# A change to a kernel

A Trainium2 kernel in raw Bass. Each change is traced through the code before it is run; then its result is given, and at the end why.

## The inputs

From the reference program:

~~~python
D_MODEL = 1024
BATCH = 1
SEQ = 512
DEPTH = 1
D_MIX = D_MODEL
D_S5 = D_MIX // 2
S5_GROUP = 16
N_S5_GROUPS = D_S5 // S5_GROUP
S5_STATE = 64
D_GDN = D_MIX - D_S5
GDN_HEAD_DIM = 128
N_GDN_HEADS = D_GDN // GDN_HEAD_DIM
CONV_WIDTH = 4
CHUNK = 64
D_IN = D_S5 + 4 * D_GDN + 2 * N_GDN_HEADS
N_EXPERT_GROUPS = 4
EXPERTS_PER_GROUP = 8
N_EXPERTS = N_EXPERT_GROUPS * EXPERTS_PER_GROUP
TOP_K_IN_GROUP = 2
D_EXPERT = D_MODEL // 4
N_MOD = 6
EPS = 1e-6
POOL_WIDTH = D_MODEL // 2
POOL_GROUPS = 4
POOL_GROUP_DIM = POOL_WIDTH // POOL_GROUPS
POOL_WINDOWS = (2, 4, 8, 16)
LRU_WIDTH = D_MODEL
LRU_HEADS = 16
LRU_HEAD_DIM = LRU_WIDTH // LRU_HEADS
RG_C = 8.0
IN_COLS = POOL_WIDTH + 2 * LRU_WIDTH + 2 * D_MODEL
N_GROUPS = 4
EXP_PER_GROUP = 4
N_EXP = N_GROUPS * EXP_PER_GROUP
TOP_K = 2
D_EXPERT_2 = D_MODEL // 2
_drawn_inputs = setup_inputs
def setup_inputs(seed=0):
    out = dict(first_inputs(seed))
    for name, value in second_inputs(seed + 1).items():
        if name != "x":
            out[name + "_2"] = value
    return out
def setup_inputs(seed=0):
    import zlib
    import numpy as np
    out = dict(_drawn_inputs(seed))
    spreads = {}
    factors = {'norm1_g': 4.548,
     'norm2_g': 3.514,
     'lam_re': 200.0,
     'lam_im': 3.611,
     'log_step': 3.437,
     's5_b_re': 6.56,
     's5_b_im': 21.31,
     's5_c_re': 4.607,
     's5_c_im': 21.588,
     'w_glu': 4.769,
     'b_glu': 55.818,
     'gdn_norm_g': 5.109,
     'norm1_g_2': 3.65,
     'pool_scale_2': 4.949,
     'conv_b_2': 2.999,
     'rg_b_r_2': 32.185,
     'rg_b_i_2': 8.0,
     'norm2_g_2': 2.743,
     'router_group_b_2': 5.149,
     'router_expert_b_2': 24.968,
     'norm_f_g_2': 22.9}
    for name, (base, spread) in spreads.items():
        noise = np.random.default_rng([zlib.crc32(name.encode()), seed]).standard_normal(out[name].shape)
        drawn = base * np.exp(spread * noise) if base else spread * noise
        out[name] = jnp.asarray(drawn.astype(out[name].dtype))
    for name, factor in factors.items():
        out[name] = (out[name] * factor).astype(out[name].dtype)
    return out
~~~

## The kernel

This version passes the check below. Parts that the changes do not touch are left out, as marked.

~~~python
from contextlib import ExitStack
import concourse.bass as bass
from concourse import mybir
F32 = mybir.dt.float32
I32 = mybir.dt.int32
U32 = mybir.dt.uint32
ALU = mybir.AluOpType
ACT = mybir.ActivationFunctionType
AX = mybir.AxisListType
P = 128
T = 512
NT = T // P
D = 1024
KD = D // P
HALF = 512
# ... lines 16 to 19 left out
NH = 4
# ... lines 21 to 35 left out
OUT0 = 18
# ... lines 37 to 42 left out
RING = 4
# ... lines 44 to 54 left out
        self.slots, self.early, self.router, self.bias, self.gu, self.dn, self.gate = slots, early, router, bias, gu, dn, gate
# ... lines 56 to 103 left out
class Steps:
    def __init__(self, eng, sem):
        self.eng, self.sem, self.n = eng, sem, 0
# ... lines 107 to 110 left out
    def link(self, ins):
        self.eng.wait_ge(self.sem, self.mark(ins))
# ... lines 113 to 134 left out
class Stream:
    def __init__(self, m, src):
        self.m, self.src, self.stop = m, src, len(src)
    def load(self, sp, lo, hi):
        for n in range(lo, min(hi, self.stop)):
# ... lines 140 to 142 left out
            if n >= RING:
                sp.wait_ge(self.m.w_free[s], self.frees(n - RING))
# ... lines 145 to 150 left out
    def wait(self, pe, n):
        pe.wait_ge(self.m.w_ready[n % RING], self.loads(n))
    def free(self, ins, n):
        ins.then_inc(self.m.w_free[n % RING], 1)
    def wait_used(self, eng, n):
        eng.wait_ge(self.m.w_free[n % RING], self.frees(n))
def modulation_and_norm(nc, m, d, s5):
    with ExitStack() as ctx:
        sem = lambda name: ctx.enter_context(nc.semaphore(name))
# ... lines 160 to 171 left out
        sc = ctx.enter_context(nc.sbuf_tensor("s5_sc", [P, 20, NS5], F32))
# ... lines 173 to 177 left out
        ps = ctx.enter_context(nc.psum_tensor("ada_ps", [P, 4, HALF], F32))
# ... lines 179 to 191 left out
        with nc.Block() as block:
# ... lines 193 to 200 left out
            def _(pool):
                st = Steps(pool, pool_own)
                pool.memset(m.ones[:], 1.0).then_inc(const, 1)
# ... lines 204 to 243 left out
            def _(act):
                st = Steps(act, aown)
                act.dma_start(b_rows, d["b_ada"].rearrange("o (n c) -> (o n) c", c=HALF)).then_inc(rows_ready, 16)
# ... lines 247 to 264 left out
                def fold_out(n):
                    act.wait_ge(folded, n + 1)
                    act.activation(m.mods[:, n * HALF:(n + 1) * HALF], ps[:, 2 + n % 2, :], ACT.Copy).then_inc(out, 1)
                for n in range(NADA):
                    m.stream.wait_used(act, ADA0 + n)
# ... lines 270 to 281 left out
                    if n == 4:
                        act.wait_ge(inverse, 1)
                        act.activation(rstd[:], ms[:], ACT.Sqrt).then_inc(root, 1)
# ... lines 285 to 297 left out
            def _(dve):
# ... lines 299 to 302 left out
                for k in range(KD):
                    dve.tensor_scalar(c_bc[:, k, :], m.ones[:, 0:32], c_act[:, k:k + 1], None, ALU.mult).then_inc(cb_done, 1)
# ... lines 305 to 426 left out
            def _(pe):
# ... lines 428 to 481 left out
                for n in range(NADA):
                    m.stream.wait(pe, ADA0 + n)
                    if n >= 2:
                        pe.wait_ge(ev, n - 1)
                    w = m.ring[:, n % RING, :].rearrange("p (k n) -> p k n", k=KD)
# ... lines 487 to 493 left out
                    m.stream.free(last, ADA0 + n)
# ... lines 495 to 507 left out
                fold_chunk(NADA - 1)
def token_mixer(nc, m, d, s5, g):
    with ExitStack() as ctx:
# ... lines 511 to 517 stand in the diff
        to_rows, rows, bu, rotated, x_out, y_mm, gel, to_ch, ch = \
            (sem(n) for n in ("torows", "rows", "bu", "rot", "x", "ymm", "gel", "toch", "ch"))
        gel_mm, sig, yout = sem("gmm"), sem("sig"), sem("yout")
        angle, waves, act_own = sem("angle"), sem("waves"), sem("aown")
        partial = buf[:, 0, :]
        h4 = lambda ap: ap.rearrange("p (h n) -> p h n", h=NH)
        by_tile = lambda ap, n: ap.rearrange("p (t h n) -> p t h n", t=NT, h=NH)
        free, state = s5.c_pow[:].rearrange("p i r c -> p (i r c)"), s5.x[:]
        qk, cm, vn = by_tile(free[:, 0:1024], CH), free[:, 1024:2048].rearrange("p (b n) -> p b n", b=4), \
            free[:, 1024:2048].rearrange("p (b n) -> p b n", b=2)
        decay = free[:, 1024:1536].rearrange("p (b n) -> p b n", b=2)
        w_t = by_tile(s5.x[:].rearrange("p r n -> p (r n)"), CH)
        cos_at, sin_at = m.big[:, 10240:12288], m.big[:, 12288:14336]
        sq, length = cos_at.rearrange("p (b n) -> p b n", b=4), cos_at[:, 0:HALF]
        k_tail = cos_at.rearrange("p (t n) -> p t n", t=NT)
        xx = sin_at.rearrange("p (t x h n) -> p t x h n", t=NT, x=2, h=NH)
# ... lines 534 to 539 stand in the diff
        tap_sum = lambda n: m.qkv[:, 8 + n % 2, :] if n < 8 else m.qkv[:, n, :]
        o_tok = sin_at[:, 0:1024].rearrange("p (b n) -> p b n", b=2)
        def channels(n, ap=None):
            if ap is None:
# ... lines 544 to 548 left out
        (AD, NAB, SP, G, BETA, GC, EGC, BG, DT, EKT, EA) = (g.col[:, n, :] for n in range(11))
# ... lines 550 to 558 left out
        vp, vn_r, so, s_r, oo, o_ev, o_sq, o_q = (sem(n) for n in ("vp", "vnr", "so", "sr", "oo", "oev", "osq", "oq"))
        orec, oroot, o_n, o_tr, fin = (sem(n) for n in ("orec", "oroot", "on", "otr", "fin"))
        def product_of(eng, n):
            if n % 4 == 3:
                m.stream.wait_used(eng, IN0 + n // 4)
            else:
                eng.wait_ge(mm, n // 4 * 3 + n % 4 + 1)
        with nc.Block() as block:
# ... lines 567 to 570 left out
            def _(dve):
# ... lines 572 to 617 left out
                tt(v3(AD), gates[:, :, 0:4], rows_of(row_at(m.rows, "dt_bias"), NT), ALU.add).then_inc(gv, 1)
# ... lines 619 to 647 left out
                def lower(t):
# ... lines 649 to 651 left out
                    st.link(tt(d4, d4, rows_of(upto_c, NH), ALU.mult))
                    st.link(tt(lt[:, t], h4(ps[:, b[0], 256:512]), d4, ALU.mult))
                    st.link(tt(qk[:, t], h4(ps[:, b[1], 0:256]), d4, ALU.mult))
                    st.link(tt(lt[:, t], lt[:, t], h4(ps[:, b[0], 0:256]), ALU.mult))
                    st.link(tt(xx[:, t, 1], lt[:, t], rows_of(lvl(0), NH), ALU.mult))
                    tt(xx[:, t, 1], rows_of(eye_c, NH), xx[:, t, 1], ALU.subtract).then_inc(x1, 1)
                    dve.wait_ge(egr, t + 1)
                    q = both[:, :, t, CH:3 * CH]
                    tt(q, q, h4(eg[:, t % 2, :]), ALU.mult).then_inc(qd, 1)
                def mask(i):
# ... lines 662 to 664 left out
                    tt(h4(cm[:, i % 4, :]), lt[:, t], rows_of(lvl(lv), NH), ALU.mult).then_inc(cmr, 1)
                def update(i):
# ... lines 667 to 672 left out
                    else:
                        tt(xx[:, t, 1], xx[:, t, 1], h4(b[:, 256:512]), ALU.subtract).then_inc(done, 1)
                        dve.wait_ge(done, i + 1)
# ... lines 676 to 684 stand in the diff
                    o = h4(o_tok[:, t % 2, :])
                    dve.wait_ge(oroot, t + 1)
                    tt(o, o, over(NAB[:, 4 * t:4 * t + 4], P), ALU.mult).then_inc(o_n, 1)
                def gate(t):
                    dve.wait_ge(o_tr, t + 1)
                    dve.wait_ge(zs, 4)
                    for a in range(2):
                        col = slice(t * P + CH * a, t * P + CH * a + CH)
                        stt(m.y_t[:, 4:8, col], h4(ps[:, 7, :])[:, :, CH * (1 - a):CH * (2 - a)], at(m.par, "gdn_g"), m.z_t[:, :, col],
                            ALU.mult, ALU.mult).then_inc(fin, 1)
                def scan_out(q):
                    dve.wait_ge(sig, q + 1)
                    tt(m.y_t[:, q, :].rearrange("p (n j) -> p n j", j=4), by_time(m.u_t[:, q, :]), by_time(buf[:, q, :]), ALU.mult)\
                        .then_inc(yout, 1)
# ... lines 699 to 731 left out
                for c in range(8):
# ... lines 733 to 737 left out
                    if c == 0:
                        dve.wait_ge(val_ev, 2)
                        dve.tensor_copy(h4(vn[s, 0, :]), val_of(0)[s]).then_inc(vn_r, 1)
                        dve.wait_ge(so, 1)
                        dve.tensor_copy(state[:, 1, :], ps[:, 1, :]).then_inc(s_r, 1)
                    else:
                        dve.wait_ge(vp, c)
                        dve.wait_ge(val_ev, 2 * t + 2)
                        tt(h4(vn[s, c % 2, :]), val_of(t)[s], h4(ps[s, 2 + c % 2, :]), ALU.subtract).then_inc(vn_r, 1)
# ... lines 747 to 754 stand in the diff
                    else:
                        dve.wait_ge(o_q, c)
# ... lines 757 to 772 stand in the diff
                def channels_out(q):
                    product_of(act, q)
                    act.activation(m.u_t[:, q, :].rearrange("p (j n) -> p j n", j=4),
# ... lines 776 to 816 left out
                def values_out(t):
                    act.wait_ge(vals, t + 1)
                    b = 4 * min(t, 1)
                    act.activation(val_of(t), h4(ps[:, b, :]), ACT.Copy).then_inc(val_ev, 1)
                    act.activation(outer[:, :, t].rearrange("p h a c -> p a h c"),
                                   ps[:, b + 1:b + 3, 0:256].rearrange("p a (h c) -> p a h c", h=NH), ACT.Copy).then_inc(val_ev, 1)
# ... lines 823 to 837 left out
                act.activation(EA[:, 0:NH], row_at(m.rows, "a_log"), ACT.Exp).then_inc(ga, 1)
# ... lines 839 to 883 left out
                act.activation(length, length, ACT.Sqrt).then_inc(root, 1)
# ... lines 885 to 895 left out
                for t in range(NT):
                    act.wait_ge(xi_ps, t + 1)
                    act.activation(xx[:, t, 0], h4(ps[:, (4, 7, 5, 6)[t], 0:256]), ACT.Copy).then_inc(xi_ev, 1)
                act.wait_ge(copied, 8)
                for i, (lv, t) in enumerate(steps):
# ... lines 901 to 903 left out
                    act.activation(w_t[:, t], h4(ps[:, i % 3, 0:256]), ACT.Copy).then_inc(w_ev, 1)
                    if i in (4, 8, 12, 16):
                        tokens_out(i // 4 - 1)
                    if i in (6, 10, 14, 18):
                        z = m.z_t[:, i // 4 - 1, :]
# ... lines 909 to 915 stand in the diff
                        act.activation(junk, o_tok[:, t % 2, h * P:(h + 1) * P], ACT.Square, accum_out=AD[:, c:c + 1]).then_inc(o_sq, 1)
                def root_of(t):
                    act.wait_ge(orec, t + 1)
                    act.activation(NAB[:, 4 * t:4 * t + 4], NAB[:, 4 * t:4 * t + 4], ACT.Sqrt).then_inc(oroot, 1)
                def sigmoid(q):
                    if q == 3:
                        m.stream.wait_used(act, GLU0)
                    else:
                        act.wait_ge(gel_mm, q + 1)
                    act.activation(buf[:, q, :], ps[:, 4 + q % 2, :], ACT.Sigmoid, bias=at(m.par, "b_glu")[:, q:q + 1])\
                       .then_inc(sig, 1)
                values_out(0)
                values_out(1)
                for c in range(8):
# ... lines 930 to 935 stand in the diff
                            act.wait_ge(o_tr, t - 1)
                        act.activation(o_tok[s, t % 2, :], ps[s, 2 + c % 2, :], ACT.Copy).then_inc(o_q, 1)
                    if c % 2:
# ... lines 939 to 945 stand in the diff
            def _(pe):
                def bank_free(n):
# ... lines 948 to 951 left out
                def bank_of(n):
                    return n % 4 if n < 16 else n % 2
                def product(n):
                    c, j = IN0 + n // 4, n % 4
                    w = m.ring[:, c % RING, :].rearrange("p (k n) -> p k n", k=KD)
                    if j == 0:
                        m.stream.wait(pe, c)
                    if n == 3:
                        pe.wait_ge(gd, 3)
                    if n >= 4:
                        bank_free(n - 4 if n < 18 else n - 2)
                    for k in range(KD):
                        last = pe.matmul(ps[:, bank_of(n), :], w[:, k, j * P:(j + 1) * P], m.a_t[:, k, :],
                                         start=(k == 0), stop=(k == KD - 1))
                    if j == 3:
                        m.stream.free(last, c)
                    else:
                        last.then_inc(mm, 1)
# ... lines 970 to 1121 left out
                def glu(lo, hi):
                    w = m.ring[:, GLU0 % RING, 0:2048].rearrange("p (k n) -> p k n", k=4)
                    for n in range(lo, hi):
                        q, k = n // 4, n % 4
                        if n == 0:
                            m.stream.wait(pe, GLU0)
                            pe.wait_ge(val_ev, 8)
                        if q >= 2 and k == 0:
                            pe.wait_ge(sig, q - 1)
                        last = pe.matmul(ps[:, 4 + q % 2, :], w[:, k, q * P:(q + 1) * P], m.u_t[:, k, :], start=(k == 0), stop=(k == 3))
                        if n == 15:
                            m.stream.free(last, GLU0)
                        elif k == 3:
                            last.then_inc(gel_mm, 1)
                def recall(c):
# ... lines 1137 to 1139 left out
                    if c >= 3:
                        pe.wait_ge(o_q, c - 2)
# ... lines 1142 to 1145 left out
                def learn(c):
                    t, s = c // 2, half[c % 2]
                    pe.wait_ge(vn_r, c + 1)
                    for h in range(NH):
# ... lines 1150 to 1152 left out
                def attend(c):
# ... lines 1154 to 1156 left out
                    if c >= 2:
                        pe.wait_ge(o_ev, c - 1)
                    for h in range(NH):
# ... lines 1160 to 1162 left out
                def turn_out(t):
                    pe.wait_ge(o_n, t + 1)
                    if t:
                        pe.wait_ge(fin, 2 * t)
                    for h in range(NH):
# ... lines 1168 to 1173 stand in the diff
                last.then_inc(gm, 1)
                product(0)
# ... lines 1176 to 1179 left out
                product(1)
                pe.wait_ge(gev, 1)
                turn_rows(0)
                product(2)
                chunk_ends()
                turn_rows(1)
                product(3)
                turn_rows(2)
                turn_rows(3)
                product(4)
                inputs(0)
                product(5)
                inputs(1)
                product(6)
                outputs(0)
                product(7)
                inputs(2)
                turn_back(0)
                product(8)
# ... lines 1199 to 1222 left out
                product(18)
                score(2)
                score(3)
                product(19)
# ... lines 1227 to 1245 left out
                for c in range(2, 8):
                    recall(c)
# ... lines 1248 to 1261 stand in the diff
        sp.wait_ge(c.up, c.ups[c.last[n - NU]])
    src = c.gu[job] if isinstance(job, int) else c.gu[bass.ds(job, 1)].rearrange("o p n -> (o p) n")
# ... lines 1264 to 1270 left out
def load_first(sp, m, c, lo, hi):
    for n in range(lo, hi):
# ... lines 1273 to 1275 left out
def mix_and_route(nc, m, c, chunk0, gate, scale, shift, g_src):
    NE, NG, EG, F, NR, NP = c.NE, c.NG, c.EG, c.F, c.NR, c.NP
    NL, NS = NG + NE, NP + EXTRA
# ... lines 1279 to 1285 stand in the diff
        rows_in = [sem(f"rows{t}") for t in range(NT)]
        late, rk_r = sem("late"), sem("rk")
        ready, a_done, both_r, count, small, spread, rank, hot, table, own, ex_r, wide_r, order_r, chosen = \
# ... lines 1289 to 1293 left out
        if g_src is not None:
# ... lines 1295 to 1304 left out
        if shift is not None:
# ... lines 1306 to 1321 left out
        eye = m.ident[0:NE, 0:NE]
        pc, pd, po = ps[0:NE, 6, 0:NE], ps[0:NE, 6, 32:33], ps[0:1, 0, 0:NR]
        ends_at = ps[:, 6, 128:128 + 2 * NE].rearrange("p (a b) -> p a b", a=2)
# ... lines 1325 to 1334 stand in the diff
            def _(sp):
                if g_src is not None:
                    sp.dma_start(scale, g_src.partition_broadcast(P)).then_inc(g_in, 16)
                load_first(sp, m, c, 0, c.early - 2)
                for t in range(NT):
                    if t == NT - 1:
                        m.stream.wait_used(sp, chunk0)
                        m.stream.wait_used(sp, chunk0 + 1)
# ... lines 1343 to 1362 left out
            def _(pe):
                def product(n):
# ... lines 1365 to 1371 stand in the diff
                        last = pe.matmul(ps[:, n % 2, :], m.y_t[:, k, t * P:(t + 1) * P], w[:, k, :], start=(k == 0),
                                         stop=(k == KD - 1))
                    if t == NT - 1:
                        m.stream.free(last, chunk0 + q)
                    else:
                        last.then_inc(mm, 1)
                def logits(t):
# ... lines 1379 to 1391 left out
                    for k in range(KD):
                        if k % 4 == 0:
                            pe.wait_ge((ev_a, ev_v)[k // 4], t + 1)
                        last = pe.matmul(ps[0:NL, 4, 0:P], w_lg[:, k, :], m.y_t[:, k, s], start=(k == 0), stop=(k == KD - 1))
# ... lines 1396 to 1398 left out
                def counts(t):
                    pe.wait_ge(both_r, t + 1)
                    last = pe.matmul(pc, m.ones[:, 0:NE], both[:, t, :], start=(t == 0), stop=(t == NT - 1))
                    last.then_inc(count, 1)
                def ranks(t):
# ... lines 1404 to 1417 stand in the diff
                        .then_inc(shift_rows, 1)
                logits(0)
                product(3)
                product(4)
# ... lines 1422 to 1424 left out
                product(5)
                product(6)
# ... lines 1427 to 1429 left out
                product(7)
# ... lines 1431 to 1439 left out
                for n, to in enumerate((flat(base_at), far_at)):
                    pe.wait_ge(wide_r, n + 1)
                    pe.matmul(to, m.ones[0:NE, :], flat(wide[:, 2 * n:2 + n, :]), start=True, stop=True).then_inc(spread, 1)
# ... lines 1443 to 1448 left out
                pe.matmul(flat(ends_at), m.ones[0:NE, :], flat(wide[:, 3:5, :]), start=True, stop=True).then_inc(spread, 1)
            @block.scalar
            def _(act):
                def root_of(t):
                    act.wait_ge(inv, t + 1)
                    act.activation(ms[:, t:t + 1], ms[:, t:t + 1], ACT.Sqrt).then_inc(root, 1)
                if gate is not None:
                    act.activation(m.gate2, m.mods[:, 5 * D:6 * D], ACT.Copy).then_inc(kept, 1)
                for t in range(NT):
# ... lines 1458 to 1462 left out
                    act.activation(m.y_t[:, 0:4, t * P:(t + 1) * P], ps[:, 2, :].rearrange("p (k n) -> p k n", k=4), ACT.Copy)\
# ... lines 1464 to 1476 left out
            def _(dve):
                st = Steps(dve, own)
                tt, ts, stt, red = dve.tensor_tensor, dve.tensor_scalar, dve.scalar_tensor_tensor, dve.tensor_reduce
                def add_product(n):
# ... lines 1481 to 1492 stand in the diff
                    dve.wait_ge(sq, t + 1)
                    r = ms[:, t:t + 1]
# ... lines 1495 to 1497 left out
                    if g_src is not None:
                        dve.wait_ge(g_in, 16)
                    for h in range(2):
                        s = slice(h * HALF, (h + 1) * HALF)
                        row = stt(a[t][:, s], m.x[:, t, s], r, scale[:, s], ALU.mult, ALU.mult)
                        if shift is not None:
# ... lines 1504 to 1506 left out
                def turned(t):
                    dve.wait_ge(tr, 2 * t + 2)
                    dve.tensor_copy(m.y_t[:, 4:8, t * P:(t + 1) * P], ps[:, 3, :].rearrange("p (k n) -> p k n", k=4)).then_inc(ev_v, 1)
                def columns(n, row):
                    by_chunk = a[n].rearrange("p (k n) -> p k n", k=KD)
                    st.link(tt(by_chunk, row.rearrange("p (k n) -> p k n", k=KD), rows_of(m.ident[:], KD), ALU.mult))
                    return red(cols[:, n, :], by_chunk, AX.X, ALU.add)
                def first_of(values, best, index, spare, n):
                    st.link(stt(spare, values, best, iot_m[:, 0:n], ALU.is_ge, ALU.mult))
                    st.link(red(index, spare, AX.X, ALU.min))
# ... lines 1517 to 1579 left out
                red(EX, prod[:, 0, 0:4], AX.X, ALU.add).then_inc(ex_r, 1)
# ... lines 1581 to 1620 left out
    to = m.y_t[:].rearrange("p k n -> p (k n)").rearrange("p (b n) -> p b n", b=4)[:, i % 2, :]
    pool.indirect_dma_start(to, None, c.x_rows, bass.IndirectOffsetOnAxis(c.token[:, i:i + 1], 0), bounds_check=T - 1,
                            oob_is_err=False).then_inc(c.got[i % 2], 16)
def experts(nc, m, c, tail_of):
    HV, NP, NJ, NX = c.HV, c.NP, len(c.steps), len(c.units)
    with ExitStack() as ctx:
        sem = lambda name: ctx.enter_context(nc.semaphore(f"{c.tag}x_{name}"))
        sb = lambda name, shape, dt=F32: ctx.enter_context(nc.sbuf_tensor(f"{c.tag}x_{name}", shape, dt))
        free = m.y_t[:].rearrange("p k n -> p (k n)").rearrange("p (b n) -> p b n", b=4)
        xg, ysb, xt = free[:, 0:2, :], free[:, 2:4, :], sb("xt", [P, KD, P])
        hs, h, ht = sb("hs", [P, 256]), sb("h", [P, 256]), sb("ht", [P, 2, P])
        ps = ctx.enter_context(nc.psum_tensor(f"{c.tag}x_ps", [P, 8, HALF], F32))
# ... lines 1633 to 1636 left out
        x.xg, x.ysb, x.xt, x.hs, x.h, x.ht, x.ps, x.listed, x.complete = xg, ysb, xt, hs, h, ht, ps, listed, complete
# ... lines 1638 to 1640 left out
        def up_done(eng, j):
            eng.wait_ge(c.up, c.ups[j])
        def down_done(eng, j):
            eng.wait_ge(c.down, c.downs[j])
        with nc.Block() as block:
# ... lines 1646 to 1744 left out
            def _(act):
# ... lines 1746 to 1756 left out
                def y_out(j):
# ... lines 1758 to 1761 left out
                    act.activation(ysb[:, i % 2, 0:HALF], ps[:, 6, :], ACT.Copy).then_inc(ya, 1)
# ... lines 1763 to 1775 left out
            def _(dve):
# ... lines 1777 to 1803 left out
                def y_out(j):
# ... lines 1805 to 1808 left out
                    if c.gate is not None:
                        tt(ysb[:, i % 2, 0:HALF], ps[:, 6, :], c.gate[:, 0:HALF], ALU.mult).then_inc(ya, 1)
                        tt(ysb[:, i % 2, HALF:D], ps[:, 7, :], c.gate[:, HALF:D], ALU.mult).then_inc(yd, 1)
                    else:
                        dve.tensor_copy(ysb[:, i % 2, HALF:D], ps[:, 7, :]).then_inc(yd, 1)
# ... lines 1814 to 1824 left out
def overflow(nc, m, c, x, ctx):
    sem = lambda name: ctx.enter_context(nc.semaphore(f"{c.tag}o_{name}"))
# ... lines 1827 to 1830 left out
    xg, ysb, xt, hs, h, ht, ps = x.xg[:, 0, :], x.ysb[:, 0, :], x.xt, x.hs, x.h, x.ht, x.ps
    idx, to, dest = sb("idx", [P, 1], U32), sb("to", [P, 1], U32), sb("dest", [P, 2], U32)
# ... lines 1833 to 1836 left out
    def all_stored(eng):
        eng.wait_ge(c.stored[0], 16 * ((NP + 1) // 2))
        eng.wait_ge(c.stored[1], 16 * (NP // 2))
    def tiles(eng, body, before):
        eng.wait_ge(x.listed, 1)
# ... lines 1842 to 1846 left out
    def sync(sp):
        def before():
            sp.wait_ge(c.down, c.downs[NJ - 1])
        def body(i):
            e = sp.value_load(c.over[0:1, bass.ds(i + 1, 1)], min_val=0, max_val=c.NE - 1)
            begun = sp.snap(i * 2 + 2)
            jobs = [sp.snap(e * HV + v) for v in range(HV)]
            used = [sp.snap(i * HV + v) for v in range(HV)]
            for v, job in enumerate(jobs):
                if v == 0:
                    sp.wait_ge(idx_r, begun)
# ... lines 1858 to 1917 left out
    def scalar(act):
# ... lines 1919 to 1923 left out
        def body(i):
# ... lines 1925 to 1933 left out
            if c.gate is None:
                act.wait_ge(down, i * HV + HV)
                for q in range(2):
                    act.activation(ysb[:, q * HALF:(q + 1) * HALF], ps[:, 6 + q, :], ACT.Copy).then_inc(ye, 1)
            act.wait_ge(stored, i * 16 + 16)
        tiles(act, body, before)
    def vector(dve):
# ... lines 1941 to 1943 left out
        def body(i):
# ... lines 1945 to 1947 left out
            if c.gate is not None:
                dve.wait_ge(down, i * HV + HV)
                for q in range(2):
                    cols = slice(q * HALF, (q + 1) * HALF)
                    dve.tensor_tensor(ysb[:, cols], ps[:, 6 + q, :], c.gate[:, cols], ALU.mult).then_inc(ye, 1)
# ... lines 1953 to 1969 left out
def combine_and_store(nc, m, c, x, ctx, d):
    sem = lambda name: ctx.enter_context(nc.semaphore(f"{c.tag}c_{name}"))
# ... lines 1972 to 1994 left out
    def scalar(act):
        for t in range(NT):
# ... lines 1997 to 2001 left out
            act.activation(ms[:, t:t + 1], ms[:, t:t + 1], ACT.Sqrt).then_inc(root, 1)
# ... lines 2003 to 2006 left out
        st = Steps(dve, own)
        stt, ts, tt = dve.scalar_tensor_tensor, dve.tensor_scalar, dve.tensor_tensor
# ... lines 2009 to 2043 left out
    s.lru, s.gate, s.pool, s.pool_y = tiles(0, 8), tiles(4096, 8), tiles(8192, 4), tiles(10240, 4)
# ... lines 2045 to 2047 left out
def combine_and_project(nc, m, c, x, ctx, d, s):
    N = NIN2 * 4
    sem = lambda name: ctx.enter_context(nc.semaphore(f"p2_{name}"))
    sb = lambda name, shape: ctx.enter_context(nc.sbuf_tensor(f"p2_{name}", shape, F32))
    pz, ps = x.ps[:, 0:4, :], x.ps[:, 4:8, :]
# ... lines 2053 to 2059 left out
    g_in, added, scaled, sq_x, sq_z, inv, root, a_ready, tr, ev, fin = \
        (sem(n) for n in ("g", "add", "z", "sqx", "sqz", "inv", "root", "a", "tr", "ev", "fin"))
# ... lines 2062 to 2065 left out
    mm, ev_a, ev_v, stored = sem("mm"), sem("eva"), sem("evv"), [sem("st0"), sem("st1")]
# ... lines 2067 to 2071 left out
    def product_of(eng, n):
        if n % 4 == 3:
            m.stream.wait_used(eng, IN20 + n // 4)
        else:
            eng.wait_ge(mm, n // 4 * 3 + n % 4 + 1)
    def copied_out(eng, n):
        if n < 16:
            eng.wait_ge(ev_a if n % 2 else ev_v, n // 2 + 1)
        elif n < 20:
            eng.wait_ge(ev_v, n - 7)
        else:
            eng.wait_ge(ev_a, n - 11)
# ... lines 2084 to 2102 left out
    def tensor(pe):
# ... lines 2104 to 2110 left out
        def product(n, cols):
            j = n % 4
            w = m.ring[:, (IN20 + n // 4) % RING, :].rearrange("p (k n) -> p k n", k=KD)
            for k in range(KD):
                last = pe.matmul(pz[:, n % 4, cols], w[:, k, j * P:(j + 1) * P], m.a_t[:, k, cols], start=(k == 0), stop=(k == KD - 1))
            return last
# ... lines 2117 to 2126 left out
        m.stream.wait(pe, IN20)
# ... lines 2128 to 2136 left out
        for n in range(N):
            if n % 4 == 0:
                m.stream.wait(pe, IN20 + n // 4)
# ... lines 2140 to 2144 left out
            else:
                last.then_inc(mm, 1)
# ... lines 2147 to 2156 left out
    def scalar(act):
        st = Steps(act, sq)
# ... lines 2159 to 2167 left out
        def roots(p):
            act.wait_ge(inv, p + 1)
            act.activation(ms[:, p, :], ms[:, p, :], ACT.Sqrt).then_inc(root, 1)
# ... lines 2171 to 2175 left out
        def first_norm(t):
            act.wait_ge(root, t // 2 + 1)
            act.activation(m.x[:, t, :], y[:, t, 0, :], ACT.Copy, scale=ms[:, t // 2, t % 2:t % 2 + 1]).then_inc(fin, 1)
        def coefficients(n):
# ... lines 2180 to 2189 left out
            act.activation(mu[:], mu[:], ACT.Sqrt).then_inc(mu_q, 1)
# ... lines 2191 to 2212 left out
        act.wait_ge(fin, NT)
        for n in range(8):
            product_of(act, 2 * n + 1)
            act.activation(s.gate[:, n, :], pz[:, (2 * n + 1) % 4, :], ACT.Gelu_apprx_tanh).then_inc(ev_a, 1)
# ... lines 2217 to 2231 left out
        st = Steps(pool, pown)
# ... lines 2233 to 2248 left out
    def vector(dve):
        st = Steps(dve, own)
        tt, ts, stt = dve.tensor_tensor, dve.tensor_scalar, dve.scalar_tensor_tensor
# ... lines 2252 to 2277 left out
        def lru_tail(n):
# ... lines 2279 to 2287 left out
            tt(s.lru[:, n, :], s.lru[:, n, :], s.gate[:, n, :], ALU.mult).then_inc(xdone, 1)
# ... lines 2289 to 2307 left out
        dve.wait_ge(fin, NT)
# ... lines 2309 to 2340 left out
def merge(nc, m, s):
    with ExitStack() as ctx:
        sem = lambda name: ctx.enter_context(nc.semaphore(f"mg_{name}"))
        ps = ctx.enter_context(nc.psum_tensor("mg_ps", [P, 4, HALF], F32))
        sg = ctx.enter_context(nc.sbuf_tensor("mg_sg", [P, 2, 2, T], F32))
        mm, used, own, done, g_in = sem("mm"), sem("used"), sem("own"), sem("done"), [sem("g0"), sem("g1")]
        gates = s.gates_t
        with nc.Block() as block:
# ... lines 2349 to 2357 left out
            def _(pe):
                m.stream.wait(pe, PRA0)
                wa = m.ring[:, PRA0 % RING, :].rearrange("p (k n) -> p k n", k=4)
                for n in range(8):
                    c, j = PRB0 + n // 4, n % 4
                    if j == 0:
                        m.stream.wait(pe, c)
# ... lines 2365 to 2377 left out
                    else:
                        last.then_inc(mm, 1)
            @block.vector
            def _(dve):
                st = Steps(dve, own)
                for n in range(8):
                    dve.wait_ge(g_in[n % 2], 32 * (n // 2 + 1))
                    if n % 4 == 3:
                        m.stream.wait_used(dve, PRB0 + n // 4)
                    else:
                        dve.wait_ge(mm, n // 4 * 3 + n % 4 + 1)
# ... lines 2389 to 2393 left out
                    dve.tensor_tensor(m.y_t[:, n, :], a0, b0, ALU.add).then_inc(done, 1)
# ... lines 2395 to 2406 left out
def moe(nc, m, c, chunk0, gate, scale, shift, g_src, tail_of):
    with ExitStack() as ctx:
        keep = lambda name, shape, dt=F32: ctx.enter_context(nc.sbuf_tensor(f"{c.tag}_{name}", shape, dt))
        c.wt, c.order = keep("wt", [P, NT, 2]), keep("order", [1, c.NR], I32)
        c.token, c.dest = keep("token", [P, c.NP + EXTRA], U32), keep("dest", [P, c.NP + EXTRA], U32)
        c.over = keep("over", [1, 1 + EXTRA], I32)
# ... lines 2413 to 2418 stand in the diff
        sb = lambda name, shape, dt=F32: ctx.enter_context(nc.sbuf_tensor(name, shape, dt))
        sem = lambda name: ctx.enter_context(nc.semaphore(name))
# ... lines 2421 to 2429 left out
        m.ring = m.store[:, 0:RING * SLOT].rearrange("p (s n) -> p s n", s=RING)
        m.units = m.store[:].rearrange("p (s n) -> p s n", s=NU - 1)
        m.big = m.store[:, RING * SLOT:STORE]
        m.par = sb("par", [P, NCOL])
        m.rows = sb("rows", [P, NROW])
        m.ident, m.ones, m.tri = sb("ident", [P, P]), sb("ones", [P, P]), sb("tri", [P, P])
# ... lines 2436 to 2440 left out
        m.w_ready = [sem(f"w_ready{n}") for n in range(RING)]
        m.w_free = [sem(f"w_free{n}") for n in range(RING)]
# ... lines 2443 to 2453 left out
        m.stream = Stream(m, src)
# ... lines 2455 to 2464 left out
        m1 = Experts(tag="m1", NE=32, NG=4, EG=8, HV=1, F=5, runs=runs1, early=5, slots=(0, 3, 4, 1, 2, 5), router="w_router", bias=None,
                     gu=d["gu"], dn=d["dn"], gate=m.gate2, x_rows=d["x_rows"], y_rows=d["y_rows"], **gathers[0], **sems)
        m2 = Experts(tag="m2", NE=16, NG=4, EG=4, HV=2, F=3, runs=runs2, early=5, slots=(2, 3, 4, 0, 1, 5), router="w_router2",
                     bias=row_at(m.rows, "router_b2"), gu=d["gu2"], dn=d["dn2"], gate=None,
# ... lines 2469 to 2471 left out
        m.y_t = m.a_t = sb("y_t", [P, KD, T])
        with ExitStack() as mixer:
            keep = lambda name, shape: mixer.enter_context(nc.sbuf_tensor(name, shape, F32))
            m.gates, m.strip = keep("gates", [P, NT * 8]), keep("strip", [P, 64])
            tiles = lambda lo, n: m.big[:, lo:lo + n * T].rearrange("p (n t) -> p n t", n=n)
            m.u_t, m.qkv, m.z_t = tiles(0, 4), tiles(2048, 12), tiles(8192, 4)
            with ExitStack() as scan:
                keep = lambda name, shape: scan.enter_context(nc.sbuf_tensor(name, shape, F32))
# ... lines 2480 to 2488 left out
                s5.cos = m.big[:, 10240:12288].rearrange("p (i n) -> p i n", i=NS5)
                s5.sin = m.big[:, 12288:14336].rearrange("p (i n) -> p i n", i=NS5)
# ... lines 2491 to 2496 stand in the diff
        moe(nc, m, m1, OUT0, mod(2), mod(4), mod(3), None, lambda *a: combine_and_project(*a, d, s))
        merge(nc, m, s)
# ... lines 2499 to 2554 left out
~~~

## The check

Each version is built for the chip and then run in the instruction-level simulator with its race detector on. The run must end, and the outputs must be finite and agree with the reference within bounds. A version can fail by a data race, a semaphore race, a deadlock, NaN or inf, wrong values, a read of memory that it has not written, or a refusal by the build. The simulator fills memory that was never written with NaN and refuses most reads of bytes that still belong to an earlier tile.

## Change 1, to the kernel above

~~~diff
--- before.py
+++ after.py
@@ -511,7 +511,7 @@
         sem = lambda name: ctx.enter_context(nc.semaphore(f"s5_{name}"))
         buf = m.spare.rearrange("p (n t) -> p n t", n=4)
         by_time = lambda ap: ap.rearrange("p (j n) -> p n j", j=4)
-        ps = ctx.enter_context(nc.psum_tensor("s5_ps", [P, 8, HALF], F32))
+        ps = m.mix_ps
         to_row, back, states, y_ps = ps[:, 4:8, :], ps[:, 4, :], ps[:, 5:7, :], ps[:, 7, :]
         mm, copied, term, conv, sil = (sem(n) for n in ("mm", "copied", "term", "conv", "sil"))
         gm, gp, gf, gev, own = (sem(n) for n in ("gm", "gp", "gf", "gev", "own"))
@@ -534,6 +534,7 @@
         eg, lt = m.spare[:, 0:1024].rearrange("p (b n) -> p b n", b=2), by_tile(m.spare[:, 1024:2048], CH)
         k_tok, v_tok = m.y_t[:, 0:4, :], m.y_t[:, 4:8, :]
         junk = free[:, 2048:2048 + P]
+        own_junk = free[:, 2048 + P:2048 + 3 * P].rearrange("p (h n) -> p h n", h=2)
         val_of = lambda t: m.qkv[:, 8:12, t * P:(t + 1) * P]
         both = m.qkv[:, 0:8, :].rearrange("p k n -> p (k n)").rearrange("p (h t n) -> p h t n", h=NH, t=NT)
         outer = both.rearrange("p h t (x c) -> p h t x c", x=4)[:, :, :, 0:4:3, :]
@@ -676,9 +677,14 @@
                         c = slice(4 * t, 4 * t + 4)
                         st.link(tt(xx[:, t, 0], xx[:, t, 1], over(BETA[:, c], CH), ALU.mult))
                         tt(xx[:, t, 1], xx[:, t, 1], over(BG[:, c], CH), ALU.mult).then_inc(xs, 1)
+                def squares(t, lo):
+                    o = h4(o_tok[:, t % 2, :])[:, lo:NH, :]
+                    dve.wait_ge(o_ev, 2 * t + 2)
+                    st.link(tt(own_junk, o, o, ALU.mult))
+                    st.link(dve.tensor_reduce(AD[:, 4 * t + lo:4 * t + NH], own_junk, AX.X, ALU.add))
                 def inverse_length(t):
                     c = slice(4 * t, 4 * t + 4)
-                    dve.wait_ge(o_sq, 4 * t + 4)
+                    dve.wait_ge(o_sq, 4 * t + 4 if t < NT - 1 else 4 * t + 2)
                     st.link(ts(NAB[:, c], AD[:, c], 1.0 / P, EPS, ALU.mult, ALU.add))
                     dve.reciprocal(NAB[:, c], NAB[:, c]).then_inc(orec, 1)
                 def shorten(t):
@@ -747,8 +753,13 @@
                     if 0 < c < 7:
                         dve.wait_ge(s_r, c)
                         st.link(tt(h4(state[:, (c + 1) % 2, :]), h4(state[:, c % 2, :]), over(g.gl[:, a, 4 * t:4 * t + 4], P), ALU.mult))
+                        if c in (4, 6):
+                            gate(c // 2 - 2)
+                            scan_out(c // 2 - 2)
                         dve.wait_ge(so, c + 1)
                         tt(state[:, (c + 1) % 2, :], state[:, (c + 1) % 2, :], ps[:, 1, :], ALU.add).then_inc(s_r, 1)
+                    if c == 7:
+                        scan_out(2)
                     dve.wait_ge(oo, c + 1)
                     if c == 0:
                         dve.tensor_copy(o_tok[o, 0, :], ps[o, 0, :]).then_inc(o_ev, 1)
@@ -757,16 +768,14 @@
                         tt(o_tok[o, t % 2, :], o_tok[o, t % 2, :], ps[o, 0, :], ALU.add).then_inc(o_ev, 1)
                     if c in (2, 4, 6):
                         inverse_length(c // 2 - 1)
-                    if c in (3, 5, 7):
+                    if c in (3, 5):
                         shorten((c - 3) // 2)
-                    if c in (4, 6):
-                        gate(c // 2 - 2)
-                        scan_out(c // 2 - 2)
-                gate(2)
+                squares(3, 2)
                 inverse_length(3)
-                scan_out(2)
+                shorten(2)
                 shorten(3)
                 scan_out(3)
+                gate(2)
                 gate(3)
             @block.scalar
             def _(act):
@@ -909,7 +918,7 @@
                         act.activation(z, z, ACT.Silu).then_inc(zs, 1)
                 def square(t):
                     act.wait_ge(o_ev, 2 * t + 2)
-                    for h in range(NH):
+                    for h in range(NH if t < NT - 1 else 2):
                         c = 4 * t + h
                         if c:
                             act.wait_ge(o_sq, c)
@@ -930,6 +939,9 @@
                     t, s = c // 2, half[1 - c % 2]
                     if c in (1, 2):
                         values_out(c + 1)
+                    if c == 6:
+                        sigmoid(3)
+                        act.activation(SP[:, 0:1], m.ones[:, 0:1], ACT.Sqrt)
                     if c:
                         act.wait_ge(vp, c)
                         if c >= 4:
@@ -939,7 +951,7 @@
                         square(t)
                     if c in (2, 4, 6):
                         root_of(c // 2 - 1)
-                    if c in (3, 4, 5, 6):
+                    if c in (3, 4, 5):
                         sigmoid(c - 3)
                 root_of(3)
             @block.tensor
@@ -1168,6 +1180,16 @@
                         n = slice(h * P, (h + 1) * P)
                         last = pe.transpose(ps[:, 7, n], o_tok[:, t % 2, n], m.ident[:])
                     last.then_inc(o_tr, 1)
+                def mixed(q, lo, hi):
+                    if lo == 4:
+                        m.stream.wait(pe, OUT0 + q)
+                        pe.wait_ge(o_q, 6 + q)
+                        pe.wait_ge(fin, 2)
+                    w = m.ring[:, (OUT0 + q) % RING, :].rearrange("p (k n) -> p k n", k=KD)
+                    for k in range(lo, hi):
+                        if k < 4:
+                            pe.wait_ge(yout, k + 1)
+                        pe.matmul(ps[:, 2 + q, :], m.y_t[:, k, 0:P], w[:, k, :], start=(k == 4), stop=(k == 3))
                 for k in range(KD):
                     o = slice(32 * (k % 4), 32 * (k % 4) + 32)
                     last = pe.matmul(ps[o, 3, :], s5.w_pad[:, k, :], m.a_t[:, k, :], start=(k < 4), stop=(k >= 4))
@@ -1248,14 +1270,22 @@
                     if c == 2:
                         values(3)
                     elif c < 7:
-                        glu(4 * c - 12, 4 * c - 8)
+                        glu(4 * c - 12, 4 * c - 10)
+                        if c in (4, 6):
+                            turn_out(c // 2 - 2)
+                        glu(4 * c - 10, 4 * c - 8)
+                    else:
+                        mixed(0, 4, 5)
                     if c < 7:
                         learn(c)
                     attend(c)
-                    if c in (4, 6):
-                        turn_out(c // 2 - 2)
+                pe.wait_ge(o_q, 7)
+                mixed(0, 5, 8)
+                mixed(1, 4, 8)
                 turn_out(2)
                 turn_out(3)
+                mixed(0, 0, 4)
+                mixed(1, 0, 4)
 def load_up(sp, m, c, n, job):
     s = c.slot(n)
     if n >= NU:
@@ -1279,7 +1309,7 @@
     with ExitStack() as ctx:
         sem = lambda name: ctx.enter_context(nc.semaphore(f"{c.tag}r_{name}"))
         sb = lambda name, shape, dt=F32: ctx.enter_context(nc.sbuf_tensor(f"{c.tag}r_{name}", shape, dt))
-        ps = ctx.enter_context(nc.psum_tensor(f"{c.tag}r_ps", [P, 8, HALF], F32))
+        ps = m.mix_ps if gate is not None else ctx.enter_context(nc.psum_tensor(f"{c.tag}r_ps", [P, 8, HALF], F32))
         mm, sc, ev, kept, sq, inv, root = (sem(n) for n in ("mm", "sc", "ev", "kept", "sq", "inv", "root"))
         a_ready, tr, ev_a, ev_v, flat_lg, lg_out, logit, g_in = \
             (sem(n) for n in ("a", "tr", "eva", "evv", "lt", "lo", "lg", "gin"))
@@ -1325,10 +1355,12 @@
         base_at, far_at = ps[:, 2, 0:2 * NE].rearrange("p (a b) -> p a b", a=2), ps[:, 3, 0:NE]
         pr = ps[:, 7, 0:NT * NE].rearrange("p (t e) -> p t e", t=NT)
         pt = ps[:, 1, 0:NS]
+        begun = 2 if gate is not None else 0
+        bank_of = lambda n: 2 + n if n < begun else n % 2
         def product_of(eng, n):
-            if n < 6:
-                eng.wait_ge(mm, n + 1)
-            else:
+            if begun <= n < 6:
+                eng.wait_ge(mm, n - begun + 1)
+            elif n >= 6:
                 m.stream.wait_used(eng, chunk0 + n % 2)
         with nc.Block() as block:
             @block.sync
@@ -1365,7 +1397,7 @@
                     t, q = n // 2, n % 2
                     if t == 0:
                         m.stream.wait(pe, chunk0 + q)
-                    if n >= 2:
+                    if n >= begun + 2:
                         pe.wait_ge(ev, n - 1)
                     w = m.ring[:, (chunk0 + q) % RING, :].rearrange("p (k n) -> p k n", k=KD)
                     for k in range(KD):
@@ -1404,14 +1436,17 @@
                     for i in range(t + 1):
                         last = pe.matmul(pr[:, t, :], (m.tri if i == t else m.ones)[:], both[:, i, :], start=(i == 0), stop=(i == t))
                     last.then_inc(rank, 1)
-                product(0)
-                product(1)
+                for n in range(begun, 2):
+                    product(n)
+                if begun:
+                    product(2)
                 if shift is not None:
                     pe.wait_ge(cols_r, 1)
                     for k in range(KD):
                         last = pe.matmul(ps[0:NL, 4, 256:257], w_lg[:, k, :], cols[:, 1, k:k + 1], start=(k == 0), stop=(k == KD - 1))
                     last.then_inc(shift_ps, 1)
-                product(2)
+                if not begun:
+                    product(2)
                 if shift is not None:
                     pe.wait_ge(shift_r, 1)
                     pe.matmul(ps[:, 4, 320:320 + NL], shift_col[:].to_broadcast([NL, P]), m.ident[0:NL, 0:NL], start=True, stop=True)\
@@ -1481,12 +1516,12 @@
                     t, q = n // 2, n % 2
                     product_of(dve, n)
                     x = m.x[:, t, q * HALF:(q + 1) * HALF]
-                    y = ps[:, n % 2, :]
+                    y = ps[:, bank_of(n), :]
                     if gate is not None:
                         y = tmp[:, n % 2, :]
                         if n >= 2:
                             dve.wait_ge(ev, n - 1)
-                        tt(y, ps[:, n % 2, :], gate[:, q * HALF:(q + 1) * HALF], ALU.mult).then_inc(sc, 1)
+                        tt(y, ps[:, bank_of(n), :], gate[:, q * HALF:(q + 1) * HALF], ALU.mult).then_inc(sc, 1)
                         dve.wait_ge(sc, n + 1)
                     tt(x, x, y, ALU.add).then_inc(ev, 1)
                 def normed(t):
@@ -2413,6 +2448,8 @@
         c.gex, c.one, c.iot = keep("gex", [P, NT, c.NG]), keep("one", [P, 10, NT]), keep("iot", [P, 64])
         c.ends = keep("ends", [1, 2, c.NE])
         mix_and_route(nc, m, c, chunk0, gate, scale, shift, g_src)
+        if gate is not None:
+            m.both_stages.close()
         experts(nc, m, c, tail_of)
 def program(nc, d):
     with ExitStack() as ctx:
@@ -2491,6 +2528,8 @@
                 modulation_and_norm(nc, m, d, s5)
                 g = Shared()
                 g.col, g.gl = keep("dr_col", [P, 11, NT * NH]), keep("dr_gl", [P, 2, NT * NH])
+                m.both_stages = ExitStack()
+                m.mix_ps = m.both_stages.enter_context(nc.psum_tensor("mix_ps", [P, 8, HALF], F32))
                 token_mixer(nc, m, d, s5, g)
         clear_semaphores(nc, m.phase_sems)
         s = second_mixer(m, d)
~~~

### Trace

1. Hunks in order.
 - `ps = m.mix_ps`: the mixer's eight PSUM banks become one tensor shared with the next stage.
 - `own_junk`: `free[:, 2176:2432]` as [P,2,128].
 - `squares(t, lo)`: DVE writes `own_junk` and `AD[:, 14:16]`; the `o_sq` threshold for t=3 becomes 14.
 - DVE scan loop: `gate`/`scan_out` for c=4 and c=6 move before `wait_ge(so, c+1)`; `scan_out(2)` moves to c=7; `shorten(2)` and `gate(2)` move to the tail.
 - ACT: `square(3)` does two heads; `sigmoid(3)` moves to the top of c=6; a dummy Sqrt writes `SP[:, 0:1]`.
 - PE: `mixed(q, lo, hi)` puts output products 0 and 1 into banks 2 and 3; `turn_out(0)` and `turn_out(1)` move between glu halves.
 - `mix_and_route`: shared `ps`, `begun`, `bank_of`, shifted `mm` counts, product(2) issued earlier.
 - `moe`/`program`: open and close `m.both_stages`.

2. PE against bank 2. `mixed(0, 4, 5)` runs at c=7 after `recall(7)`, which uses bank 3 (2+7%2). Bank 2 was last read at c=6 by ACT (`o_q` reaches 6, since ACT increments once per c≥1) and by DVE in the `vn` subtraction (`vn_r` reaches 7). `pe.wait_ge(o_q, 6 + q)` covers ACT. DVE is covered because `learn(6)` already made PE wait on `vn_r` 7. Bank 2 is free.

3. Bank 3. `mixed(1, 4, 8)` waits `o_q` 7. Is the DVE read at c=7 (`vn_r` 8) ordered? `learn(7)` is skipped. `attend(7)` consumes `vn` of chunk 7, so it needs that write; its wait lies in lines 1154 to 1156, left out. A correct `attend` cannot read `vn` without it, and `attend(7)` precedes `mixed(1, 4, 8)` on PE. Nothing printed opposes this.

4. Accumulation. Does anything clear the written bits inside the group? Order in bank 2: k=4 (`start`), then `attend(7)` in bank 0, k=5,6,7, bank 3's k=4 to 7, `turn_out` in bank 7, then k=0 to 3. The Trainium skill's PSUM page says a first matmul clears bits only in its own 2 KiB bank. No other bank's start touches banks 2 or 3, so each sum holds all eight k.

5. Operands of `mixed`. `y_t[:, 4:8, 0:128]` is written by `gate(0)`, two increments, and `fin` 2 is awaited. `y_t[:, k, :]` for k<4 comes from `scan_out(k)`, in order 0,1,2,3, and `yout` k+1 is awaited. Later `gate(1)` to `gate(3)` write columns 128 and up, disjoint from 0:128. Weights: NADA is 12 chunks, five input chunks, GLU0=17, so OUT0=18 sits in slot 2 and 19 in slot 3, freed by input chunks 14 and 15. The mixer's load lines are left out, but the next stage's sync program starts with `load_first` and later waits for these chunks to be used, and no load of them stands before that wait. They are therefore issued earlier, and their slots free long before c=7.

6. Deadlock trial, c=4. PE: `recall(4)`, glu 4..5, `turn_out(0)` waits `o_n` 1. That is `shorten(0)` at DVE c=3, which needs `oroot` 1 (ACT c=2), `orec` 1 (DVE c=2), `o_sq` 4 (ACT c=1). All earlier. DVE c=4 `gate(0)` waits `o_tr` 1 from that point, and `scan_out(0)` waits `sig` 1 (ACT c=3, `gel_mm` 1 from PE c=3). PE's `learn(4)` needs `vn_r` 5, issued by DVE before the gate. No cycle.

7. c=6 and c=7. `turn_out(1)` needs `o_n` 2 (DVE c=5) and `fin` 2. ACT c=6 begins with `sigmoid(3)`, waiting for GLU0 use, at PE c=6 glu 14..15. glu q=3 waits `sig` 2 (ACT c=4). PE c=6 needs `o_q` 4 in `recall(6)`. Does PE need anything of ACT c=6 before glu ends? No. PE c=7 then waits `o_q` 6, produced after `sigmoid(3)`. DVE c=7 `scan_out(2)` waits `sig` 3 (ACT c=5). Closed.

8. Tail. DVE: `squares(3, 2)` waits `o_ev` 8; `inverse_length(3)` waits `o_sq` 14, exactly 12 plus two from `square(3)`. `shorten(2)` needs `oroot` 3 (ACT c=6), `shorten(3)` needs `oroot` 4 after `orec` 4, just issued. `gate(2)` needs `o_tr` 3: PE `turn_out(2)` waits `o_n` 3 and `fin` 4 (gates 0 and 1). `turn_out(3)` waits `fin` 6, from `gate(2)`. `mixed(0, 0, 4)` needs `yout` 4, from `scan_out(3)` before `gate(2)`. The chain ends.

9. `squares`: o is [P,2,128], product [P,2,128], reduced into [P,2] at `AD[:, 14:16]`; ACT writes columns 12 and 13 only. Both DVE steps are linked, so the same-engine read-after-write that the Trainium skill's VectorE page warns of is covered. `own_junk` ends at 2432 of `free`; the shape of `c_pow` is left out. It starts where `junk` ends, so they do not overlap.

10. Moved writers of `y_t`. `scan_out` now precedes the waits for `learn(4)` and `learn(6)`. Does PE still read `k_tok`? Any `scan_out` follows a `sig`, which follows `gel_mm`, which follows `val_ev` 8, so all `values` are out. Even if a learn read `k_tok` tile t, `scan_out(q)` replaces tile q, and tiles 0, 1, 2 are past by c=4, 6, 7. `o_tok` slot 0 holds t=2 until the late `shorten(2)`; c=6 and 7 use slot 1. Safe.

11. Dummy Sqrt writes `SP`, a gate column used in forming the decay before the scan. ACT reaches it after `o_ev` waits, DVE having long left that stage. `m.ones` is set. No printed later reader.

12. Next stage. product(2) is the first on PE, `mm` 1; `product_of(2)` waits 2-2+1=1; n=5 waits 4, the fourth increment; n=6,7 use the stream. Banks: n=2 in 0, n=3 in 1, n=4 waits `ev` 3 (n=2 consumed), n=5 `ev` 4. product(2) skips the stream wait (t=1), but PE itself waited for OUT0 and OUT0+1 in `mixed`. Chunks are still freed by n=6 and 7.

13. `add_product(0)` has no wait before it reads bank 2, whose last matmul carries no increment. What orders it? The previous block's end. The same boundary already orders `gate(3)`'s writes of `y_t`, whose final `fin` nobody awaits, against the next stage's matmuls. That PE's matmuls are ordered there alike is the natural reading.

14. Banks 2 and 3 are rewritten by transposes of `m.x`, which wait for `ev` 1 and 2. So the DVE reads come first. The shift product is in bank 4.

15. Space. `mix_ps` holds all eight banks from after the modulation's PSUM is released until `both_stages.close()`, before `experts` allocates. m1 has a gate; a later gateless call allocates its own. No double occupancy.

16. No fault was found. The riskiest access is the waitless DVE read of banks 2 and 3 in the next stage, closed by the block boundary of step 13; next is bank 3's reuse, closed by `o_q` 7 and `attend(7)`. The forecast is a pass.

Verdict before the run: it passes the check (chance of passing: 85 in 100).

### Result

The version passed the check. It also gave the right result on a Trainium2 chip.

## Why change 1 passed

A near version read memory that it had not written, or went out of bounds:

~~~text
RuntimeError: Attempt to read data for psum tensor m1r_ps (id: 5) accessed memory that's potentially conflicting with
  - s5_ps (line 514, 
~~~

From that version to this one:

~~~diff
--- before.py
+++ after.py
@@ -512,5 +512,5 @@
         buf = m.spare.rearrange("p (n t) -> p n t", n=4)
         by_time = lambda ap: ap.rearrange("p (j n) -> p n j", j=4)
-        ps = ctx.enter_context(nc.psum_tensor("s5_ps", [P, 8, HALF], F32))
+        ps = m.mix_ps
         to_row, back, states, y_ps = ps[:, 4:8, :], ps[:, 4, :], ps[:, 5:7, :], ps[:, 7, :]
         mm, copied, term, conv, sil = (sem(n) for n in ("mm", "copied", "term", "conv", "sil"))
@@ -1310,5 +1310,5 @@
         sem = lambda name: ctx.enter_context(nc.semaphore(f"{c.tag}r_{name}"))
         sb = lambda name, shape, dt=F32: ctx.enter_context(nc.sbuf_tensor(f"{c.tag}r_{name}", shape, dt))
-        ps = ctx.enter_context(nc.psum_tensor(f"{c.tag}r_ps", [P, 8, HALF], F32))
+        ps = m.mix_ps if gate is not None else ctx.enter_context(nc.psum_tensor(f"{c.tag}r_ps", [P, 8, HALF], F32))
         mm, sc, ev, kept, sq, inv, root = (sem(n) for n in ("mm", "sc", "ev", "kept", "sq", "inv", "root"))
         a_ready, tr, ev_a, ev_v, flat_lg, lg_out, logit, g_in = \
@@ -2449,4 +2449,6 @@
         c.ends = keep("ends", [1, 2, c.NE])
         mix_and_route(nc, m, c, chunk0, gate, scale, shift, g_src)
+        if gate is not None:
+            m.both_stages.close()
         experts(nc, m, c, tail_of)
 def program(nc, d):
@@ -2527,4 +2529,6 @@
                 g = Shared()
                 g.col, g.gl = keep("dr_col", [P, 11, NT * NH]), keep("dr_gl", [P, 2, NT * NH])
+                m.both_stages = ExitStack()
+                m.mix_ps = m.both_stages.enter_context(nc.psum_tensor("mix_ps", [P, 8, HALF], F32))
                 token_mixer(nc, m, d, s5, g)
         clear_semaphores(nc, m.phase_sems)
~~~

The weak point is the carried-over sum. `mixed` writes output products 0 and 1 into `ps[:, 2 + q, :]` during `token_mixer`, and `add_product` reads `ps[:, bank_of(n), :]`, banks 2 and 3, in `mix_and_route`. Both stages must hold one tensor. `ps = m.mix_ps` in each gives that: `mix_ps` is opened on `m.both_stages` before `token_mixer`, outlives that function's `ExitStack`, and closes before `experts` allocates its PSUM.

The near version allocated `s5_ps` in one stage and `m1r_ps` in the other. Its message says a read of `m1r_ps` met memory conflicting with `s5_ps`; the reading instruction is not named, but it is likely the DVE read of bank 2, because `product(0)` and `product(1)` are no longer issued under `m1r_ps`. The rule, from the message and the stated check, is that most reads through a later tensor are refused where the bytes still belong to an earlier one. Before the change every bank read under `m1r_ps` was first written there.

The values also hold: `start=(k == 4)` opens each group once in its own bank, and the Trainium skill's PSUM page limits that clear to the bank. `product_of` shifts the `mm` counts by `begun`.

The trace in hindsight. The forecast was right. Step 1 has one slip, since `gate(2)` already stood after the loop and only moves later there, behind `scan_out(3)`. Step 13 met the deciding access, the DVE read of banks 2 and 3 with no wait, but closed it only on ordering, and that on "the natural reading" of a block boundary. It did not ask under which tensor the bytes were written. Step 15 had the lifetime of `mix_ps`, yet used it only for space. The result settles step 13 for the checker, and the reported right result on a chip agrees with it.

Recounted and sound: `o_sq` 14, `mm` 1 to 4, `o_q` 6 and 7, `fin` 2, 4 and 6. Step 3 rested on left-out lines of `attend`, step 5 on left-out loads, and step 9 on the unprinted shape of `c_pow`.

To carry over. When a change lets one stage write PSUM that the next stage reads, check that both use the same allocated tensor and that it stays open across the boundary, as well as the order and the semaphore counts.
